# A change to a kernel

A Trainium2 kernel in raw Bass. Each change is traced through the code before it is run; then its result is given, and at the end why.

## The inputs

From the reference program:

~~~python
D_MODEL = 1024
BATCH = 1
SEQ = 512
DEPTH = 2
GRID_W = 64
CTX_LEN = 256
HEAD_DIM = 64
MIX_HALF = D_MODEL // 2
N_MOD = 9
D_FF = ((8 * D_MODEL // 3 + 127) // 128) * 128
EPS = 1e-6
ROPE_THETA = 10000.0
NEG = -1e30
N_EVEN = (DEPTH + 1) // 2
N_ODD = DEPTH // 2
A_HEADS = MIX_HALF // HEAD_DIM
A_KV_HEADS = A_HEADS // 4
WINDOW = 128
A_BLOCK = 128
A_W = A_HEADS * HEAD_DIM
A_KV = A_KV_HEADS * HEAD_DIM
B_GROUPS = MIX_HALF // HEAD_DIM
B_CHUNK = 128
B_W = B_GROUPS * HEAD_DIM
EVEN_SPLIT = [A_W, A_W + A_KV, A_W + 2 * A_KV, A_W + 2 * A_KV + B_W]
EVEN_IN = A_W + 2 * A_KV + 2 * B_W
EVEN_MIX = A_W + B_W
POOL_WINDOWS = (2, 4, 8, 16)
C_GROUPS = len(POOL_WINDOWS)
C_W = MIX_HALF
C_GROUP_W = C_W // C_GROUPS
D_HEADS = MIX_HALF // HEAD_DIM
D_W = D_HEADS * HEAD_DIM
NA_ROWS = 8
NA_COLS = 16
ODD_SPLIT = [C_W, C_W + D_W, C_W + 2 * D_W]
ODD_IN = C_W + 3 * D_W
ODD_MIX = C_W + D_W
DEPTH_2 = 1
HEAD_DIM_2 = 128
DN_HEADS = D_MODEL // 256
CONV_WIDTH = 4
CHUNK = 64
def setup_inputs(seed=0):
    out = dict(first_inputs(seed))
    for name, value in second_inputs(seed + 1).items():
        if name != "x":
            out[name + "_2"] = value
    return out
def setup_inputs(seed=0):
    import zlib
    import numpy as np
    out = dict(_drawn_inputs(seed))
    spreads = {}
    factors = {'ctx': 2.836,
     'a_q_gain': 8.0,
     'a_k_gain': 8.0,
     'a_sink': 8.0,
     'b_v_gain': 7.67,
     'b_bias': 3.44,
     'c_scale': 2.851,
     'd_q_gain': 8.0,
     'd_k_gain': 8.0,
     'd_rpb': 8.0,
     'norm_w_2': 5.685,
     'dn_dt_bias_2': 8.0,
     'dn_norm_w_2': 8.0,
     'q_norm_w_2': 8.0,
     'k_norm_w_2': 8.0}
    for name, (base, spread) in spreads.items():
        noise = np.random.default_rng([zlib.crc32(name.encode()), seed]).standard_normal(out[name].shape)
        drawn = base * np.exp(spread * noise) if base else spread * noise
        out[name] = jnp.asarray(drawn.astype(out[name].dtype))
    for name, factor in factors.items():
        out[name] = (out[name] * factor).astype(out[name].dtype)
    return out
~~~

## The kernel

This version passes the check below. Parts that the changes do not touch are left out, as marked.

~~~python
import concourse.bass as bass
from concourse import mybir
import math
import numpy as np
from contextlib import ExitStack
P = 128
D = 1024
KD = D // P
TX, TC = 512, 256
T = TX + TC
TZ = T + 2
ZROW = T + 64
# ... lines 13 to 24 left out
UNIT = WMAX // 2
UNITS = 7
HF = TX - P
# ... lines 28 to 44 left out
        self.name, self.tiles, self.chunks, self.mode = name, tiles, chunks, mode
# ... lines 46 to 62 left out
        self.first = k == 0 and stage.name.endswith("up0")
        self.made = (3, 4, 2) if k == 1 and stage.name.endswith("up0") else (0, 1, 2)
        self.order = (0, 1, 2, 3, 4, 6, 5) if self.first else tuple(range(UNITS))
def plan():
    stages = []
    for f in range(4):
        for i, (_, pairs) in enumerate(PARTS[f]):
# ... lines 70 to 79 left out
    second = [Stage("dn_in", 12, KD, "x"), Stage("dn_z", 4, KD, "x"), Stage("gates_dn", 8, KD, "x")]
# ... lines 81 to 86 left out
def stream(stages):
    ada = Stage("ada", ADA_START, 2, "own_x")
    tiles, mods = [], {}
# ... lines 90 to 101 left out
    for _ in range(ADA_START):
# ... lines 103 to 113 left out
def build(nc, t):
    f32, f32r = mybir.dt.float32, mybir.dt.float32r
    ALU, ACT, AX = mybir.AluOpType, mybir.ActivationFunctionType, mybir.AxisListType
    STAGES = plan()
    ST = {s.name: s for s in STAGES}
    TILES, ADA, MODS = stream(STAGES)
    PROD, NTILES = TILES[ADA_START:], len(TILES)
    ctx = ExitStack()
    with ctx:
        place = {"at": (nc.sbuf_base + 63) // 64 * 64}
# ... lines 124 to 127 left out
        def sb(name, at, shape, dt=f32):
            return nc.alloc_sbuf_tensor_at(name, [P] + list(shape), dt, offset=at)
# ... lines 130 to 136 left out
        FM_AT = region(words(5, UNIT))
        R_SIZE = 24 * words(T)
        R_AT = region(R_SIZE)
        SCR_AT = region(words(4, T))
# ... lines 141 to 153 left out
        ident = small("ident", [P])
# ... lines 155 to 162 left out
        ZQ_AT = region(words(4, P))
# ... lines 164 to 169 left out
        nmx = small("nmx", [4])
# ... lines 171 to 176 left out
        psum = ctx.enter_context(nc.psum_tensor("psum", [P, 4096], f32))
# ... lines 178 to 196 left out
        assert behind_last + words(D + ROW) <= hid_at and behind + words(D + ROW) <= R_AT + words(23, T)
        assert ZL_AT == ZH_AT + words(KD, ZROW)
        fgate = sb("fgate", SCR_AT, [2, FW])
        fup = sb("fup", SCR_AT + words(2, ROW), [2, FW])
        assert 4 * ROW <= 3 * T
        s_u = sb("s_u", SCR_AT + words(3, T), [FW])
        xin = sb("xin", ZH_AT, [6, D])
        adaw = sb("adaw", R_AT, [12, 1024])
        xsq = sb("xsq", SCR_AT, [2, D])
        rf = sb("rf", R_AT + words(23, T), [T])
        ev = sb("ev", R_AT, [15, T])
        e2 = R_AT + words(15, T)
# ... lines 209 to 214 left out
        assert e3 + words(6, 512) <= R_AT + words(23, T)
        epart = sb("epart", e3 + words(2, TX), [TX])
        esq = sb("esq", e3 + words(3, TX), [2, T])
# ... lines 218 to 227 stand in the diff
        er = sb("er", SCR_AT + words(4, 640) + words(3, P), [108])
        nsinks = sb("nsinks", SCR_AT + words(4, 640) + words(3, P) + words(112), [8])
        assert 4 * 640 + 3 * P + 120 <= 4 * T
        ox = sb("ox", R_AT, [8, TX])
        okv = sb("okv", R_AT + words(8, TX), [8, T])
        pcnt = sb("pcnt", R_AT + words(8, TX) + words(5, T), [4, TX])
        o2 = R_AT + words(8, TX) + words(8, T)
# ... lines 235 to 245 left out
        assert o3 + words(3, PADP) + words(4, P) + words(80) <= R_AT + words(23, T)
        assert 2 * 512 <= 3 * PADP
        od_s = sb("od_s", SCR_AT, [3, 512])
        osq = sb("osq", SCR_AT + words(2, T), [2, T])
        DW = TX + 4
        dn = sb("dn", R_AT, [12, DW])
# ... lines 252 to 298 left out
        def S(name):
            if name not in made:
                made[name] = ctx.enter_context(nc.semaphore(name))
            return made[name]
        raw_loaded = [S(f"raw_loaded{c}") if c % 2 == 0 else S(f"ada_loaded{c}") for c in range(2 * NRAW)]
        w_hi, w_lo, tile_done, drained = S("w_hi"), S("w_lo"), S("tile_done"), S("drained")
# ... lines 305 to 314 left out
        DUOS = []
        READS, COPIES = [0], [0]
        for tile in PROD:
            if isinstance(tile, Pair):
# ... lines 319 to 322 left out
                tile.waits = [[] for _ in range(UNITS)]
                if tile.first:
                    tile.banks, tile.sums_free = {0: 4, 1: 3, 2: 2, 3: 5, 4: 6, 6: 7, 5: 4}, banks.pop(0)
                    assert banks.pop(1) == tile.sums_free
                    tile.waits[5].append((snapped, copied + 1))
                    free = {2: (f_read, read + 1), 3: (f_read, read + 2), 5: (f_read, read + 3), 6: (f_read, read + 5),
                            7: (f_read, read + 6), 4: (f_gate, 3 * s + 2)}
                else:
                    a, b, c = (2, 3, 1) if odd else (4, 5, 0)
                    tile.banks = {0: a, 1: b, 2: a, 3: b, 4: a, 6: a, 5: c}
                    for step, sem, count in ((2, snapped, copied + 1), (3, snapped, copied + 2), (4, snapped, copied + 3),
                                             (6, f_read, read + 2)):
                        tile.waits[step].append((sem, count))
                    free = {a: (f_read, read + 4), b: (f_read, read + 1), c: (f_read, read + 3)}
                for step, bank in sorted(tile.banks.items()):
                    if bank in banks:
                        tile.waits[step].append(banks.pop(bank))
# ... lines 340 to 358 left out
            if tile.n in DR:
                last_in[slot] = (drained, DR[tile.n])
# ... lines 361 to 374 left out
        class Load:
# ... lines 376 to 383 left out
            def lo(self, a=0, b=None):
# ... lines 385 to 414 left out
        SPLITS, OWN, SUMS_AT = {}, {}, {}
# ... lines 416 to 430 left out
        for at in [(PROD[0].n, 0), (PROD[1].n, 0)]:
# ... lines 432 to 453 left out
        for n, beside in MODS.items():
# ... lines 455 to 461 left out
        def all_drained(stage):
            return DR[stage.n[-1]]
# ... lines 464 to 556 left out
        def chunk_products(stage, n, q, xh, xl):
            at = TILES[n].slot * stage.pitch
            hi, lo = hi_of(n), lo_of(n)
# ... lines 560 to 596 left out
        def act_tiles(act, stage, use=None):
# ... lines 598 to 742 left out
        EVEN, ODD, GROUPS = (5, UNITS + 1), (0, 3), ((5, 7), (2, 5), (0, 2))
# ... lines 744 to 749 left out
        def z_forms(act, k, c):
            raw_form, scale = forms(c // 2)[0], norm_scale(k)
            first, second = (EVEN, ODD)[c % 2]
# ... lines 753 to 756 left out
        def z_shifts(pool, k, c):
            layer, kind = NORM_SHIFT[k]
            raw_form = forms(c // 2)[0]
            first, second = (EVEN, ODD)[c % 2]
# ... lines 761 to 840 left out
        def norm_logs(act, k):
            act.wait_ge(n_sum, k + 1)
            at = norm_first(k)
            nc.scalar.activation(rf[:, at:T], psum[:, NPS[k] + at:NPS[k] + T], ACT.Ln,
                                 bias=eps_c[:, 0:1], scale=1.0 / D).then_inc(n_sd, 1)
# ... lines 846 to 855 left out
        def beside(pe, k, q):
# ... lines 857 to 876 left out
        def norm_act(act, k, tokens, scale, bias):
            act.wait_ge(n_sum, k + 1)
            nc.scalar.activation(ncol[:, 0:tokens // P], psum[:, NSUM:NSUM + tokens // P], ACT.Sqrt,
                                 bias=eps_c[:, 0:1], scale=1.0 / D).then_inc(n_sd, 1)
            act.wait_ge(mod_done, MOD_OF_NORM[k])
            for c in range(KD):
                act.wait_ge(n_t, c + 1)
                nc.scalar.activation(scr[:, c % 2, 0:tokens], scr[:, c % 2, 0:tokens], ACT.Identity,
                                     bias=bias(c, 0), scale=scale(c, 0)).then_inc(n_zf, 1)
# ... lines 886 to 963 left out
        def formed_act(act, f, up, pairs):
            for k, n in enumerate(up.n):
# ... lines 966 to 999 left out
                nc.scalar.activation(fgate[:, 1, 0:HF], fgate[:, 1, 0:HF], ACT.Silu,
                                     bias=fgate[:, 1, HF:HF + 1]).then_inc(f_silu, 1)
# ... lines 1002 to 1006 left out
                nc.scalar.activation(fgate[:, 0, TC:HF], fgate[:, 0, TC:HF], ACT.Silu,
                                     bias=fgate[:, 0, HF:HF + 1]).then_inc(silu_done, 1)
# ... lines 1009 to 1017 left out
        def formed_dve(dve, f, up, pairs):
            late = []
            for k, n in enumerate(up.n):
# ... lines 1021 to 1056 left out
                else:
                    own = [4, 5, 6] if OWN[n] or before.first else [2, 3, 4, 5, 6]
# ... lines 1059 to 1171 left out
        def ffn_act(act, f):
# ... lines 1173 to 1175 left out
            for up, down, pairs in ffn_parts(f):
                def silu(n, j):
# ... lines 1178 to 1186 left out
                    else:
                        act.wait_ge(gate_scaled, pairs + j // 2 + 1)
                        for g, _, _, a in up.parts:
                            part = to[:, a:a + (TX, TC)[g]]
                            last = nc.scalar.activation(part, part, ACT.Silu,
                                                        bias=gshift[:, j // 2 % 2, g:g + 1])
# ... lines 1193 to 1254 left out
        def link(eng, name, ins):
            chain[name] = chain.get(name, 0) + 1
            ins.then_inc(S(name + "_chain"), 1)
            eng.wait_ge(S(name + "_chain"), chain[name])
# ... lines 1259 to 1490 left out
        def head_roots(act, gr):
            act.wait_ge(hn_mm, gr.items[-1].k + 1)
            nc.scalar.activation(gr.rr[:, 0, 0:gr.total], psum[:, gr.sums:gr.sums + gr.total], ACT.Sqrt,
                                 bias=eps_c[:, 0:1], scale=gr.mean).then_inc(hn_sd, 1)
# ... lines 1495 to 1524 left out
        at_qk, at_s, at_e, at_p, at_t, at_pc, at_pv, at_o = [S("att_" + x) for x in
            ("scores", "scores_read", "exp", "probs", "transposed", "probs_t", "pv", "out")]
        O0, PT0 = 3072, 2048
        class Unit:
            def __init__(self, keys, segs, vals, out, s, pt):
                self.keys, self.segs, self.vals, self.out, self.s, self.pt = keys, segs, vals, out, s, pt
            def scores(self, c, w):
                return psum[:, 1024 + c:1024 + c + w]
            def probs(self, c, w):
                return self.s[:, self.i % 2, c:c + w]
# ... lines 1535 to 1545 left out
        def att_pe(pe, name, fill):
            us = units[name]
            for i in range(len(us) + 2):
                if i < len(us):
                    u = us[i]
                    if i >= 1:
                        pe.wait_ge(at_s, u.u)
                    for q, k, c, w in u.keys:
                        last = nc.tensor.matmul(u.scores(c, w), q, k, start=True, stop=True)
                    last.then_inc(at_qk, 1)
                if 1 <= i < len(us) + 1:
                    u = us[i - 1]
                    pe.wait_ge(at_p, u.u + 1)
                    if u.i >= 1:
                        pe.wait_ge(at_pc, u.u)
# ... lines 1561 to 1563 left out
                    last.then_inc(at_t, 1)
                if i > 1:
                    u = us[i - 2]
                    pe.wait_ge(at_pc, u.u + 1)
                    if u.i >= 1:
                        pe.wait_ge(at_o, u.u)
# ... lines 1570 to 1572 left out
                    last.then_inc(at_pv, 1)
                fill(att_fills(name)[i])
        def att_act(act, name, fill):
            us = units[name]
            for i in range(len(us) + 2):
                if 1 <= i < len(us) + 1:
                    u = us[i - 1]
                    act.wait_ge(at_t, u.u + 1)
                    if u.i >= 2:
                        act.wait_ge(at_pv, u.u - 1)
                    nc.scalar.activation(u.pt[:, u.u % 2, 0:len(u.vals) * P],
                                         psum[:, PT0:PT0 + len(u.vals) * P], ACT.Copy).then_inc(at_pc, 1)
                if i < len(us):
                    u = us[i]
                    w, k = len(u.vals) * P, u.u % 4
                    act.wait_ge(at_s, u.u + 1)
                    nc.scalar.activation(u.probs(0, w), u.probs(0, w), ACT.Exp, bias=nmx[:, k:k + 1],
                                         accum_out=rsum[:, k:k + 1]).then_inc(at_e, 1)
                fill(att_fills(name)[i])
        def att_dve(dve, name, fill, settle):
            us = units[name]
            def scale_scores(u):
                w, k = len(u.vals) * P, u.u % 4
                dve.wait_ge(at_qk, u.u + 1)
                if u.i > 1:
                    dve.wait_ge(at_t, u.u - 1)
# ... lines 1599 to 1602 left out
                link(dve, "dve", nc.vector.reduce_max(nmx[:, k:k + 1], u.probs(0, w), AX.X))
                nc.vector.tensor_scalar(nmx[:, k:k + 1], nmx[:, k:k + 1], -1.0, None, ALU.mult).then_inc(at_s, 1)
            def divide(u):
                w, k = len(u.vals) * P, u.u % 4
                dve.wait_ge(at_e, u.u + 1)
                link(dve, "dve", nc.vector.reciprocal(rinv[:, k:k + 1], rsum[:, k:k + 1]))
                nc.vector.tensor_scalar(u.probs(0, w), u.probs(0, w), rinv[:, k:k + 1], None,
                                        ALU.mult).then_inc(at_p, 1)
            for i in range(len(us) + 2):
# ... lines 1612 to 1615 left out
                if i < len(us):
                    divide(us[i])
                if i > 1:
                    u = us[i - 2]
                    dve.wait_ge(at_pv, u.u + 1)
                    nc.vector.tensor_copy(u.out, u.output()).then_inc(at_o, 1)
        ev_loaded, ev_mask_in = consts, S("masks_loaded")
        EV_IN = 16 * len(const_loads) + 48
        EQ, EU, EO = ST["ev_qkv"], ST["ev_uv"], ST["ev_out"]
        e_sq, e_sum, e_root, e_r, e_spr, e_kn, e_rot, e_part, e_rope = [S("ev_" + x) for x in
            ("sq", "sum", "root", "r", "spread", "k_normed", "rotated", "rot_parts", "roped")]
# ... lines 1627 to 1638 stand in the diff
            def __init__(self, *stages):
                self.units = [(s, k, q) for s in stages for k in range(s.tiles) for q in range(s.chunks)]
                self.at, self.late = 0, []
# ... lines 1642 to 1652 left out
        def even_pool(pool):
            pool.wait_ge(tile_done, done(EQ.n[0] - 1))
            pool.dma_start(ropea[:], t["c_ropea"]).then_inc(ev_loaded, 16)
            pool.dma_start(wst[:], t["wst"]).then_inc(ev_loaded, 16)
# ... lines 1657 to 1702 stand in the diff
        DRAIN, CUBE, TANH, GELU = at(-3, 0), at(-2, 1), at(-2, 2), at(-1, 3)
        VV_SQUARE, VV_GAIN, VV_SUM = [{i: k for i, k in x.items() if k < 4} for x in (at(-1, 3), at(0, 4), at(1, 5))]
        VV_ROOT = 15
        VV_STEPS = {16 + a: a for a in range(6)}
        MIX_STEPS = {34 + s: s for s in range(12)}
        CAT_ROWS = [QROW, QROW + 1, QROW + 2, UROW, UROW + 1, UROW + 2, UROW + 3, QROW + 3]
# ... lines 1709 to 1715 stand in the diff
                last = token_sums(c, sq[:, a * P:(a + 1) * P], pick)
            last.then_inc(sem, 1)
        def qk_sums(pe, i):
            pe.wait_ge(e_sq, i + 1)
            if i:
                pe.wait_ge(e_root, i)
            if i < 2:
                item_sums(pe, KROW + i, 6 * i, sel64[:, 18:19], e_sum, esq[:, i % 2])
# ... lines 1724 to 1730 left out
        def qk_square(act, i):
            row = KROW + i if i < 2 else QROW + i - 2
            act.wait_ge(drained, DR[EQ.n[row]])
            if i >= 2:
                act.wait_ge(e_sum, i - 1)
            nc.scalar.activation(esq[:, i % 2], ev[:, row, :], ACT.Square).then_inc(e_sq, 1)
        def qk_root(act, i):
            act.wait_ge(e_sum, i + 1)
            if i < 2:
                nc.scalar.activation(er[:, 6 * i:6 * i + 6], psum[:, E_SUM + 6 * i:E_SUM + 6 * i + 6], ACT.Sqrt,
                                     bias=eps_c[:, 0:1], scale=1.0 / 64).then_inc(e_root, 1)
            else:
                c = 12 * i - 12
                nc.scalar.activation(er[:, c:c + 12], psum[:, E_SUM + c:E_SUM + c + 12], ACT.Sqrt,
                                     bias=eps_c[:, 2:3], scale=1.0).then_inc(e_root, 1)
# ... lines 1746 to 1753 left out
        def k_spread(pe, i):
            pe.wait_ge(e_r, i + 1)
            if i:
                pe.wait_ge(e_kn, i)
# ... lines 1758 to 1762 left out
        def k_norm(dve, i):
            dve.wait_ge(e_spr, i + 1)
            nc.vector.scalar_tensor_tensor(ev[:, KROW + i, :], ev[:, KROW + i, :], cols[:, AK:AK + 1],
                                           psum[:, E_SPR:E_SPR + T], ALU.mult, ALU.mult).then_inc(e_kn, 1)
        ROTATIONS = [QROW, KROW, KROW + 1, QROW + 1, QROW + 2, QROW + 3]
        def rotate(pe, j):
            row = ROTATIONS[j]
            if row < 2:
                pe.wait_ge(e_kn, row + 1)
            else:
                pe.wait_ge(drained, DR[EQ.n[row]])
# ... lines 1774 to 1779 left out
        def rope(dve, j):
# ... lines 1781 to 1784 left out
            if j:
                dve.wait_ge(e_rope, j)
            nc.vector.tensor_tensor(epart[:], psum[:, E_ROT:E_ROT + TX], sin, ALU.mult).then_inc(e_part, 1)
# ... lines 1788 to 1794 left out
            nc.vector.tensor_tensor(x, x, epart[:], ALU.add).then_inc(e_rope, 1)
        def chunks_pe(pe, run, count):
            for s, k, q in run.take(count, True):
                n = s.n[k]
                if q == 0:
                    weights_ready(pe, n)
                last = chunk_products(s, n, q, zh, zl)
                if q == s.chunks - 1:
                    last.then_inc(tile_done, 1)
        def beside_act(act, run, i, count):
            row = lambda k: ev[:, VVROW + k, :]
            if i in DRAIN:
                k = DRAIN[i]
                act.wait_ge(drained, DR[EU.n[k]])
                if k:
                    act.wait_ge(g_done, k)
                else:
                    act.wait_ge(v_tr, 1)
                nc.scalar.activation(gpart[:], row(k), ACT.Square).then_inc(g_sq, 1)
            if i in TANH:
                k = TANH[i]
                act.wait_ge(g_cube, k + 1)
                nc.scalar.activation(gpart[:], gpart[:], ACT.Tanh, scale=GELU_CUBE * GELU_IN).then_inc(g_tanh, 1)
            for s, k, q in run.take(count, True):
                if q == 0:
                    hi_beside(act, s.n[k])
            if i in VV_SQUARE:
                k = VV_SQUARE[i]
                act.wait_ge(g_done, k + 1)
                if k >= 2:
                    act.wait_ge(v_sum, k - 1)
                nc.scalar.activation(esq[:, k % 2], row(k), ACT.Square, scale=0.5).then_inc(v_sq, 1)
            if i in VV_GAIN:
                k = VV_GAIN[i]
                nc.scalar.activation(row(k), row(k), ACT.Copy, scale=cols[:, BV + k:BV + k + 1]).then_inc(v_gained, 1)
            if i == VV_ROOT:
                act.wait_ge(v_sum, 4)
                nc.scalar.activation(vr[:], psum[:, E_SUM + 64:E_SUM + 112], ACT.Sqrt,
                                     bias=eps_c[:, 0:1], scale=1.0 / 64).then_inc(e_root, 1)
        def beside_dve(dve, run, i, count):
            row = lambda k: ev[:, VVROW + k, :]
            if i in DRAIN:
                k = DRAIN[i]
                drain_row(dve, EU, EU.n[k], ev[:, VVROW + k])
            if i in GELU:
                k = GELU[i]
                dve.wait_ge(g_tanh, k + 1)
                nc.vector.scalar_tensor_tensor(row(k), gpart[:], 1.0, row(k), ALU.add, ALU.mult).then_inc(g_done, 1)
            if i in CUBE:
                k = CUBE[i]
                dve.wait_ge(g_sq, k + 1)
                nc.vector.scalar_tensor_tensor(gpart[:], gpart[:], 1.0 / GELU_CUBE, row(k),
                                               ALU.add, ALU.mult).then_inc(g_cube, 1)
            for s, k, q in run.take(count, True):
                if q == 0:
                    lo_beside(dve, s.n[k])
            if i == VV_ROOT + 1:
                dve.wait_ge(e_root, 7)
                link(dve, "dve", nc.vector.reciprocal(vr[:], vr[:]))
                nc.vector.tensor_scalar(vr[:], vr[:], 0.5, None, ALU.mult).then_inc(e_r, 1)
# ... lines 1855 to 1863 left out
        def vv_rows_dve(dve, a):
            dve.wait_ge(e_r, 7)
            dve.wait_ge(vv_tr, a + 1)
            by_head = lambda ap: ap.rearrange("p (m h d) -> p m h d", m=4, h=2)
            r = vr[:].rearrange("p (m a h) -> p a m h", m=4, a=6)[:, a]
            nc.vector.tensor_tensor(by_head(vvt[:, a, :]), by_head(psum[:, E_MIX:E_MIX + 512]),
                                    r.unsqueeze(3).to_broadcast([P, 4, 2, 64]), ALU.mult).then_inc(vv_cp, 1)
# ... lines 1871 to 1883 left out
        def mix_dve(dve, s):
            a, first = s % 6, s // 6 * 2
            mix = psum[:, E_MIX:E_MIX + 256].rearrange("p (m n) -> p m n", m=2)
            dve.wait_ge(mx_mm, s + 1)
            link(dve, "dve", nc.vector.tensor_tensor(mb[:], mix, bbias[:, first:first + 2], ALU.add))
            u = ev[:, UROW + first:UROW + first + 2, a * P:(a + 1) * P]
            nc.vector.scalar_tensor_tensor(u, mb[:], 0.5, u, ALU.mult, ALU.mult).then_inc(mx_d, 1)
        CAT_PARTS = ((0, TX, TC), (TX, T, 0))
        def cat_hi(act, j):
            c, row = CAT_CHUNKS[j], CAT_ROWS[j]
            if row >= UROW:
                act.wait_ge(mx_d, 6 if c < 2 else 12)
            else:
                act.wait_ge(at_o, 12 * (c - 4) + 12)
            for s, e, to in CAT_PARTS:
                last = nc.scalar.activation(zh[:, c, to:to + e - s], ev[:, row, s:e], ACT.Copy)
            last.then_inc(ev_cat_hi, 1)
        def cat_lo(dve, j):
            c, row = CAT_CHUNKS[j], CAT_ROWS[j]
            dve.wait_ge(ev_cat_hi, j + 1)
            for s, e, to in CAT_PARTS:
                last = nc.vector.tensor_tensor(zl[:, c, to:to + e - s], ev[:, row, s:e],
                                               zh[:, c, to:to + e - s], ALU.subtract)
            last.then_inc(ev_cat_lo, 1)
        def even_pe(pe):
# ... lines 1909 to 1919 left out
            run = Along(EU)
            for turn in range(EV_TURNS):
                if turn == 0:
# ... lines 1923 to 1925 left out
                if turn == 1:
                    pe.wait_ge(e_kn, 2)
                    for a in range(6):
                        last = nc.tensor.transpose(psum[:, E_VT + a * P:E_VT + (a + 1) * P],
                                                   ev[:, VROW, a * P:(a + 1) * P], ident[:])
# ... lines 1931 to 1933 left out
                if turn == 2:
                    rotate(pe, 3)
                    qk_sums(pe, 5)
                if turn == 3:
                    rotate(pe, 4)
                if turn == 4:
# ... lines 1940 to 2005 stand in the diff
        def even_act(act):
            def along(n, k):
                if k == 0:
# ... lines 2009 to 2014 left out
            act_tiles(act, EQ, along)
            run = Along(EU)
            for turn in range(EV_TURNS):
# ... lines 2018 to 2058 stand in the diff
            def along(n, k):
                if k == 2:
                    dve.wait_ge(n_r, 2)
                    nc.vector.tensor_scalar(permqe[:], perm_a[:], cols[:, AQ:AQ + 1], None, ALU.mult).then_inc(e_perm, 1)
# ... lines 2063 to 2070 left out
            drain_to(dve, EQ, ev, norm=1, then=along)
            run = Along(EU)
            for turn in range(EV_TURNS):
                if turn == 0:
                    k_norm(dve, 1)
                rope(dve, turn + 1)
                if turn == 1:
                    dve.wait_ge(v_tr, 1)
                    for d in range(2):
                        last = nc.vector.tensor_copy(vdup[:, :, :, d, :], psum[:, E_VT:E_VT + T]
                                                     .rearrange("p (a g d) -> p a g d", a=6, g=2))
                    last.then_inc(v_cp, 1)
# ... lines 2083 to 2092 stand in the diff
                r = slice(u.k, u.k + 1)
                dve.wait_ge(at_sink, i + 1)
                link(dve, "dve", nc.vector.tensor_tensor(rsum[:, r], rsum[:, r], esink[:, r], ALU.add))
                link(dve, "dve", nc.vector.reciprocal(rinv[:, r], rsum[:, r]))
                nc.vector.tensor_scalar(u.probs(), u.probs(), rinv[:, r], None, ALU.mult).then_inc(at_p, 1)
            def maximum(i):
                u = EUNITS[i]
                m = nmx[:, u.k:u.k + 1]
# ... lines 2101 to 2124 stand in the diff
        OX, OKV0, OKV, OO = ST["od_in_x"], ST["od_in_kv0"], ST["od_in_kv"], ST["od_out"]
        od_loaded, OD_IN = consts, EV_IN + 32
        nb_in = [S("nb_or_swa_loaded0"), S("nb_or_swa_loaded1")]
        q_padded = S("odd_query_padded")
        pool_in, pool_mm, pool_cp = S("pooled"), S("pool_sum"), S("pool_copied")
        o_sq, o_sum, o_factors, o_rep, o_spr, o_kn, o_vals, o_cat_hi, o_cat_lo = [S("odd_" + x) for x in
            ("sq", "sum", "factors", "repeated", "spread", "k_normed", "values_turned", "cat_hi", "cat_lo")]
# ... lines 2132 to 2142 left out
        class OddUnit:
            def __init__(self, i):
                self.i, self.u, self.hd, self.n = i, total["u"] + i, i // 4, i % 4
                self.pair = i >= len(OD_CHUNKS) + 2
                self.second = i > len(OD_CHUNKS) + 2
# ... lines 2148 to 2150 left out
                if self.n < 3:
                    at, self.bias = self.n * P, nbias[:, self.hd % 2, 0:512]
                    self.keys = [(k[:, at:at + 256], 0, 256), (k[:, TX:T], 256, 256)]
                    tiles = (self.n, self.n + 1, 4, 5)
                else:
                    self.bias = nbias[:, self.hd % 2, 256:768]
                    self.keys = [(k[:, TX:T], 0, 256), (k[:, 0:P], 256, P), (k[:, 3 * P:TX], 256 + P, P)]
                    tiles = (4, 5, 0, 3)
# ... lines 2159 to 2167 left out
            def scores(self):
                at = O_S[self.pair and self.i % 2]
                return psum[:, at:at + 512]
            def probs(self):
                return od_s[:, self.i % 3, :]
# ... lines 2173 to 2203 left out
        def odd_pool(pool):
# ... lines 2205 to 2216 left out
            for hd in range(2, 8):
                pool.wait_ge(at_s, OU0 + 4 * (hd - 1))
# ... lines 2219 to 2231 left out
        def q_square(act, m):
            act.wait_ge(drained, DR[OX.n[4 + m]])
# ... lines 2234 to 2242 left out
        def k_square(act, m):
            act.wait_ge(drained, kv_done(m, 0))
# ... lines 2245 to 2260 left out
        def od_root(act, k):
# ... lines 2262 to 2265 left out
            nc.scalar.activation(f, psum[:, O_AUX:O_AUX + f.shape[-1]], ACT.Sqrt,
                                 bias=eps_c[:, 0:1], scale=1.0 / 64).then_inc(o_factors, 1)
# ... lines 2268 to 2270 left out
        def k_repeat(act, m):
            act.wait_ge(o_factors, factors(m + 1))
            nc.scalar.activation(osq[:, m % 2, :].rearrange("p (n d) -> p n d", n=12),
                                 od_factors(m + 1).unsqueeze(2).to_broadcast([P, 12, 64]),
                                 ACT.Copy).then_inc(o_rep, 1)
# ... lines 2276 to 2333 left out
        def odd_pe(pe):
# ... lines 2335 to 2365 left out
            def score(i):
                u = OUNITS[i]
                if i % 4 == 0:
                    pe.wait_ge(q_padded, 2 * u.m + 2)
                    pe.wait_ge(o_kn, 2 * u.m + 2)
                if i == len(OD_CHUNKS) + 3:
                    pe.wait_ge(drained, all_drained(OKV))
                if i:
                    pe.wait_ge(at_s, u.u - u.second)
                for k, c, w in u.keys:
                    last = nc.tensor.matmul(u.scores()[:, c:c + w], u.query, k, start=True, stop=True)
                last.then_inc(at_qk, 1)
            def transposes(i):
                u = OUNITS[i]
                pe.wait_ge(at_p, u.u + 1)
                if i:
                    pe.wait_ge(at_pc, u.u)
                for j in range(4):
                    last = nc.tensor.transpose(psum[:, O_PT + j * P:O_PT + (j + 1) * P],
                                               u.probs()[:, j * P:(j + 1) * P], ident[:])
                last.then_inc(at_t, 1)
            def values(i):
                pair = OUNITS[i:i + 2]
                pe.wait_ge(at_pc, pair[1].u + 1)
                if i % 8 == 0:
                    pe.wait_ge(o_vals, copied(pair[0].m, 1))
                if i:
                    pe.wait_ge(at_o, pair[0].u - 2 * pair[0].second)
                for j in range(4):
                    for u in pair:
                        last = nc.tensor.matmul(u.sums(), u.vals[j], od_pt[:, u.i % 2, j * P:(j + 1) * P],
                                                start=j == 0, stop=j == 3)
                last.then_inc(at_pv, 2)
# ... lines 2399 to 2482 left out
        def odd_dve(dve):
# ... lines 2484 to 2551 left out
            def divide(u):
                r = slice(u.k, u.k + 1)
                dve.wait_ge(at_e, u.u + 1)
                link(dve, "dve", nc.vector.reciprocal(rinv[:, r], rsum[:, r]))
                nc.vector.tensor_scalar(u.probs(), u.probs(), rinv[:, r], None, ALU.mult).then_inc(at_p, 1)
# ... lines 2557 to 2590 left out
        def along_pe(pe, run, count, then=None):
# ... lines 2592 to 2644 left out
        def bank(b, n=512):
# ... lines 2646 to 3126 left out
        for hd in range(4):
# ... lines 3128 to 3468 left out
        for first in heads:
# ... lines 3470 to 3496 left out
    j, at = i // 32, i % 32 * 16 + i // 32 * 4
# ... lines 3498 to 3503 left out
        lo, hi = np.clip(tok - w // 2, 0, TX), np.clip(tok + w - w // 2, 0, TX)
# ... lines 3505 to 3524 left out
    first = [0, 2, 1, 3]
# ... lines 3526 to 3537 left out
        for j, (at, pairs) in enumerate(PARTS[i]):
# ... lines 3539 to 3593 left out
~~~

## The check

Each version is built for the chip and then run in the instruction-level simulator with its race detector on. The run must end, and the outputs must be finite and agree with the reference within bounds. A version can fail by a data race, a semaphore race, a deadlock, NaN or inf, wrong values, a read of memory that it has not written, or a refusal by the build. The simulator fills memory that was never written with NaN and refuses most reads of bytes that still belong to an earlier tile. The race detector takes semaphore waits and drains, with what follows from them, as order. Queue order serves between TensorE's matmuls and transposes, except in the row-tile case below; on another engine it does not order a compute instruction's write after an earlier compute instruction's read, whatever the distance. It also counts as data races, when nothing orders them, two engines on one PSUM bank and 32-partition quadrant, reads included; two matmuls from different row tiles of one tiling mode into one bank and quadrant; and two Pool instructions in which different Q7 cores both read or both write the same 16 partitions, the cores being counted from each operand's start partition. A wait on an engine's compute instruction covers its earlier compute instructions. Most reads of SBUF or PSUM bytes last written under another tensor's name are refused, padding included.

## Change 1, to the kernel above

~~~diff
--- before.py
+++ after.py
@@ -218,10 +218,7 @@
         assert 3 * TX + 2 * T <= 6 * 512
         gpart = sb("gpart", R_AT + words(2, T), [T])
         mb = sb("mb", R_AT + words(2, T), [2, P])
-        zq = sb("zq", ZQ_AT, [4, P], f32r)
-        kh = sb("kh", FM_AT, [2, T], f32r)
-        kl = sb("kl", R_AT, [2, T], f32r)
-        ev_s = sb("ev_s", SCR_AT, [2, 640])
+        ev_s = [sb("ev_s", SCR_AT, [2, 640]), sb("ev_s_odd", FM_AT, [2, 640])]
         ev_pt = sb("ev_pt", SCR_AT + words(2, 640), [2, 640])
         ev_mask = sb("ev_mask", SCR_AT + words(4, 640), [2 * P])
         permqe = sb("permqe", SCR_AT + words(4, 640) + words(2, P), [P])
@@ -1627,12 +1624,11 @@
         e_perm, v_tr, v_cp, v_sq, v_sum, v_gained = [S(x) for x in
             ("ev_perm", "v_transposed", "v_copied", "vv_sq", "vv_sum", "vv_gained")]
         g_sq, g_cube, g_tanh, g_done = [S(x) for x in ("gelu_sq", "gelu_cube", "gelu_tanh", "gelu_done")]
-        at_sink, zq_lo = S("att_sink"), S("ev_query_lo")
-        ek_hi, eq_hi, ek_lo = e_sq, e_sq, e_kn
-        EK_HI, EQ_HI, EK_LO = 6, 9, 2
+        at_sink, ctx_done = S("att_sink"), S("ev_context_scores")
         vv_tr, vv_cp, mx_mm, mx_d, ev_cat_hi, ev_cat_lo = [S(x) for x in
             ("vv_transposed", "vv_copied", "mix_sum", "mix_done", "ev_cat_hi", "ev_cat_lo")]
-        E_SUM, E_SPR, E_ROT, E_VT, E_S, E_PT, E_OUT, E_MIX = 3584, 2048, 3072, 2048, 1024, 2048, 3072, 3584
+        E_SUM, E_SPR, E_ROT, E_VT, E_PT, E_OUT, E_MIX = 3584, 2048, 3072, 2048, 2560, 3200, 3584
+        E_CTX = 1536
         KROW, VROW, QROW, VVROW, UROW = 0, 2, 3, 7, 11
         GELU_CUBE, GELU_IN = 0.044715, math.sqrt(2 / math.pi)
         class Along:
@@ -1657,46 +1653,44 @@
             pool.dma_start(bbias[:], t["bbias"]).then_inc(ev_loaded, 16)
             pool.wait_ge(n_sum, 2)
             pool.dma_start(ev_mask[:], t["c_ev_mask"]).then_inc(ev_mask_in, 16)
-            for i, u in enumerate(EUNITS):
-                if i < 4:
-                    pool.wait_ge(eq_hi, EQ_HI)
-                else:
-                    pool.wait_ge(at_pc, i - 3)
-                nc.gpsimd.tensor_tensor(u.place[u.beside], u.query, u.place[u.r], ALU.subtract).then_inc(zq_lo, 1)
         class EvenUnit:
             def __init__(self, u, hd, n):
                 self.u, self.hd, self.n = u, hd, n
                 r = self.r = slice(hd % 2 * 64, hd % 2 * 64 + 64)
-                self.beside = slice(64 - r.start, 128 - r.start)
                 g, s = hd // 4, slice(n * P, (n + 1) * P)
-                self.place = zq[:, hd % 2 * 2 + n % 2, :]
                 lo, hi = (max(n - 1, 0), min(n + 1, 3)) if n < 4 else (0, -1)
                 self.local = (hi - lo + 1) * P
-                self.keys = [((kh[:, g, TX:T], kl[:, g, TX:T]), 256, 256)]
-                if self.local:
-                    near = slice(lo * P, (hi + 1) * P)
-                    self.keys.append(((kh[:, g, near], kl[:, g, near]), 512, self.local))
-                self.own_s = 1024 if u < SECOND_S or u % 2 else 0
+                ctx, near = ev[r, KROW + g, TX:T], ev[r, KROW + g, lo * P:(hi + 1) * P]
+                if hd % 2 == 0:
+                    self.c0, at = E_CTX + 256, E_CTX + 512
+                    self.keys = [(ctx, self.c0, 256)] + [(near, at, self.local)] * (n < 4)
+                else:
+                    self.c0 = at = E_CTX - (self.local if n < 4 else 384)
+                    self.keys = [(near, at, self.local), (ctx, E_CTX, 256)] if n < 4 else [(ctx, at, 256)]
                 self.masks, self.mask_pe = None, []
-                if u >= SECOND_S:
-                    self.mask_pe = [(512, 0)] * (0 < n < 4) + [(512 + (n > 0) * P + P, P)] * (n < 3)
+                if u >= MASK_PE:
+                    self.mask_pe = [(at, 0)] * (0 < n < 4) + [(at + (n > 0) * P + P, P)] * (n < 3)
                 elif n in (1, 2):
-                    self.masks = (self.scores(512, 3 * P).rearrange("p (a k) -> p a k", a=3)[:, 0:3:2, :],
+                    self.masks = (psum[:, at:at + 3 * P].rearrange("p (a k) -> p a k", a=3)[:, 0:3:2, :],
                                   ev_mask[:].rearrange("p (a k) -> p a k", a=2))
                 elif n < 4:
-                    self.masks = (self.scores(512 + (n == 0) * P, P), ev_mask[:, (n == 0) * P:(n == 0) * P + P])
-                tiles = [4, 5] + list(range(lo, hi + 1))
+                    self.masks = (psum[:, at + (n == 0) * P:at + (n == 0) * P + P],
+                                  ev_mask[:, (n == 0) * P:(n == 0) * P + P])
+                own = list(range(lo, hi + 1))
+                tiles = [4, 5] + own if hd % 2 == 0 else own + [4, 5]
                 self.vals = [vdup[:, x, g, hd % 2, :] for x in tiles]
-                self.c0, self.w, self.k = 256, len(tiles) * P, u % 4
+                self.w, self.k = len(tiles) * P, u % 4
                 self.factor = 12 + 12 * (hd // 2) + 2 * n + hd % 2
                 self.query, self.pair_out = ev[r, QROW + hd // 2, s], ev[:, QROW + hd // 2, s]
-            def scores(self, c, w):
-                return psum[:, self.own_s + c:self.own_s + c + w]
+            def scores(self):
+                return psum[:, self.c0:self.c0 + self.w]
             def probs(self):
-                return ev_s[:, self.u % 2, 0:self.w]
-        SECOND_S = 32
+                return ev_s[self.u // 2 % 2][:, self.u % 2, 0:self.w]
+        MASK_PE = 32
         EUNITS = [EvenUnit(12 * m + 2 * n + j, 2 * m + j, n) for m in range(4) for n in range(6) for j in range(2)]
+        EPAIRS = [EUNITS[i:i + 2] for i in range(0, len(EUNITS), 2)]
         NE = total["u"] = len(EUNITS)
+        NEP = len(EPAIRS)
         EV_TURNS = 5
         def at(first, later):
             return {(5 * k - 5 + later if k else first): k for k in range(8)}
@@ -1709,7 +1703,7 @@
         CAT_CHUNKS = [4, 5, 6, 0, 1, 2, 3, 7]
         CAT_STEPS = {31: 0, 33: 1, 38: 2, 42: 3, 44: 4, 47: 5, 48: 6}
         def chunks_at(i):
-            return (1, 2, 1, 2, 2)[(i - 1) % 5] if i else 2
+            return 0 if i > 31 else (1, 2, 1, 2, 2)[(i - 1) % 5] if i else 2
         def item_sums(pe, row, at, pick, sem, sq):
             for a in range(6):
                 c = E_SUM + at + a * pick.shape[-1]
@@ -1940,66 +1934,69 @@
                     rotate(pe, 5)
                 chunks_pe(pe, run, 3)
             pe.wait_ge(v_cp, 1)
-            pe.wait_ge(ek_lo, EK_LO + 2)
+            pe.wait_ge(e_rope, 6)
             pe.wait_ge(drained, all_drained(EQ))
             pe.wait_ge(ev_mask_in, 16)
-            def score(i):
-                u = EUNITS[i]
-                pe.wait_ge(zq_lo, i + 1)
-                if i == SECOND_S:
-                    pe.wait_ge(drained, all_drained(EU))
-                elif i:
-                    pe.wait_ge(at_e, i if i < SECOND_S else i - 1)
-                for (k_hi, k_lo), c, w in u.keys:
-                    masks = u.mask_pe if c == 512 else []
-                    nc.tensor.matmul(u.scores(c, w), u.place, k_hi, start=True, stop=False)
-                    last = nc.tensor.matmul(u.scores(c, w), u.place, k_lo, start=False, stop=not masks)
-                    for at, m in masks:
-                        last = nc.tensor.matmul(u.scores(at, P), ident[:], ev_mask[:, m:m + P], start=False,
-                                                stop=(at, m) == masks[-1])
-                last.then_inc(at_qk, 1)
-            def transposes(i):
-                u = EUNITS[i]
-                pe.wait_ge(at_p, i + 1)
-                if i >= 1:
-                    pe.wait_ge(at_pc, i)
+            def score(p):
+                pair = EPAIRS[p]
+                if p:
+                    pe.wait_ge(at_e, 2 * p)
+                for j in range(len(pair[0].keys)):
+                    for u in pair:
+                        k, c, w = u.keys[j]
+                        own = [c <= at < c + w for at, _ in u.mask_pe]
+                        if j and c == E_CTX:
+                            pe.wait_ge(ctx_done, p + 1)
+                        last = nc.tensor.matmul(psum[:, c:c + w], u.query, k, start=True, stop=not any(own))
+                        if j == 0 and u is pair[0]:
+                            last.then_inc(ctx_done, 1)
+                for u in pair:
+                    for at, m in u.mask_pe:
+                        last = nc.tensor.matmul(psum[:, at:at + P], ident[:], ev_mask[:, m:m + P], start=False,
+                                                stop=(at, m) == u.mask_pe[-1])
+                last.then_inc(at_qk, 2)
+            def transposes(u):
+                pe.wait_ge(at_p, u.u + 1)
+                if u.u >= 1:
+                    pe.wait_ge(at_pc, u.u)
                 for j in range(len(u.vals)):
+                    if j == 4 and u.u >= 2:
+                        pe.wait_ge(at_o, u.u // 2 * 2 - 2)
                     last = nc.tensor.transpose(psum[:, E_PT + j * P:E_PT + (j + 1) * P],
                                                u.probs()[:, j * P:(j + 1) * P], ident[:])
                 last.then_inc(at_t, 1)
-            def values(i):
-                pair = EUNITS[i:i + 2]
-                pe.wait_ge(at_pc, i + 2)
-                if i >= 2:
-                    pe.wait_ge(at_o, i)
-                tiles = len(pair[0].vals)
+            def values(pair):
+                first, second = pair
+                pe.wait_ge(at_pc, second.u + 1)
+                if first.u:
+                    pe.wait_ge(at_o, first.u)
+                tiles = len(first.vals)
                 for j in range(tiles):
                     for u in pair:
                         last = nc.tensor.matmul(psum[u.r, E_OUT:E_OUT + P], u.vals[j],
                                                 ev_pt[:, u.u % 2, j * P:(j + 1) * P],
                                                 start=j == 0, stop=j == tiles - 1)
                 last.then_inc(at_pv, 2)
-            for i in range(SECOND_S + 1):
-                score(i)
-                chunks_pe(pe, run, chunks_at(i))
+            def beside_units(i):
                 if i in VV_SUM:
                     vv_sums(pe, VV_SUM[i])
-                if i >= 3 and i % 2:
-                    values(i - 3)
-                if i >= 1:
-                    transposes(i - 1)
                 if i in VV_STEPS:
                     vv_rows_pe(pe, VV_STEPS[i])
-            score(SECOND_S + 1)
-            for i in range(SECOND_S + 1, NE + 2):
-                if i + 1 < NE:
-                    score(i + 1)
-                if i % 2:
-                    values(i - 3)
-                if i <= NE:
-                    transposes(i - 1)
                 if i in MIX_STEPS:
                     mix_pe(pe, MIX_STEPS[i])
+            for p in range(NEP + 2):
+                if p < NEP:
+                    score(p)
+                chunks_pe(pe, run, chunks_at(2 * p))
+                if p >= 2:
+                    values(EPAIRS[p - 2])
+                if 1 <= p <= NEP:
+                    transposes(EPAIRS[p - 1][0])
+                beside_units(2 * p)
+                chunks_pe(pe, run, chunks_at(2 * p + 1))
+                if 1 <= p <= NEP:
+                    transposes(EPAIRS[p - 1][1])
+                beside_units(2 * p + 1)
             def chunk_there(q):
                 pe.wait_ge(ev_cat_lo, CAT_CHUNKS.index(q) + 1)
             products(pe, EO, zh, zl, ready=chunk_there)
@@ -2018,41 +2015,29 @@
                 if turn < 3:
                     qk_root(act, turn + 3)
                 beside_act(act, run, turn - EV_TURNS, 3)
-                if turn in (2, 3):
-                    act.wait_ge(e_rope, turn)
-                    nc.scalar.activation(kh[:, turn - 2, :], ev[:, KROW + turn - 2, :], ACT.Copy).then_inc(ek_hi, 1)
-            def query_hi(i):
-                u = EUNITS[i]
-                return nc.scalar.activation(u.place[u.r], u.query, ACT.Copy)
-            act.wait_ge(e_rope, 6)
-            for i in range(4):
-                last = query_hi(i)
-            last.then_inc(eq_hi, 1)
-            for i in range(NE + 2):
-                if i < NE:
-                    u = EUNITS[i]
-                    act.wait_ge(at_s, i + 1)
-                    nc.scalar.activation(u.probs(), u.scores(u.c0, u.w), ACT.Exp, bias=nmx[:, u.k:u.k + 1],
+            def copy_turned(u):
+                act.wait_ge(at_t, u.u + 1)
+                if u.u >= 2:
+                    act.wait_ge(at_pv, u.u // 2 * 2)
+                nc.scalar.activation(ev_pt[:, u.u % 2, 0:u.w], psum[:, E_PT:E_PT + u.w], ACT.Copy).then_inc(at_pc, 1)
+            for p in range(NEP + 2):
+                for u in EPAIRS[p] if p < NEP else ():
+                    act.wait_ge(at_s, u.u + 1)
+                    nc.scalar.activation(u.probs(), u.scores(), ACT.Exp, bias=nmx[:, u.k:u.k + 1],
                                          scale=er[:, u.factor:u.factor + 1],
                                          accum_out=rsum[:, u.k:u.k + 1]).then_inc(at_e, 1)
                     nc.scalar.activation(esink[:, u.k:u.k + 1], cols[:, SINK + u.hd:SINK + u.hd + 1], ACT.Exp,
                                          bias=nmx[:, u.k:u.k + 1]).then_inc(at_sink, 1)
-                if 1 <= i < NE - 3:
-                    act.wait_ge(at_qk, i)
-                    query_hi(i + 3)
-                if 1 <= i <= NE:
-                    u = EUNITS[i - 1]
-                    act.wait_ge(at_t, i)
-                    if i >= 3:
-                        act.wait_ge(at_pv, (i - 1) // 2 * 2)
-                    nc.scalar.activation(ev_pt[:, u.u % 2, 0:u.w], psum[:, E_PT:E_PT + u.w], ACT.Copy).then_inc(at_pc, 1)
-                if i >= 3 and i % 2:
-                    u = EUNITS[i - 3]
-                    act.wait_ge(at_pv, i - 1)
+                if p >= 2:
+                    u = EPAIRS[p - 2][0]
+                    act.wait_ge(at_pv, u.u + 2)
                     nc.scalar.activation(u.pair_out, psum[:, E_OUT:E_OUT + P], ACT.Copy).then_inc(at_o, 2)
-                beside_act(act, run, i, chunks_at(i))
-                if i in CAT_STEPS:
-                    cat_hi(act, CAT_STEPS[i])
+                for i in (2 * p, 2 * p + 1):
+                    if 1 <= p <= NEP:
+                        copy_turned(EPAIRS[p - 1][i % 2])
+                    beside_act(act, run, i, chunks_at(i))
+                    if i in CAT_STEPS:
+                        cat_hi(act, CAT_STEPS[i])
             cat_hi(act, 7)
             form_act(act, 2, EO)
         def even_dve(dve):
@@ -2083,10 +2068,6 @@
                 if 1 <= turn <= 3:
                     qk_factor(dve, turn + 2)
                 beside_dve(dve, run, turn - EV_TURNS, 3)
-                if turn >= 3:
-                    g = turn - 3
-                    dve.wait_ge(ek_hi, EK_HI + g + 1)
-                    nc.vector.tensor_tensor(kl[:, g, :], ev[:, KROW + g, :], kh[:, g, :], ALU.subtract).then_inc(ek_lo, 1)
             dve.wait_ge(e_r, 6)
             def divide(i):
                 u = EUNITS[i]
@@ -2101,24 +2082,24 @@
                 dve.wait_ge(at_qk, i + 1)
                 if u.masks:
                     link(dve, "dve", nc.vector.tensor_tensor(u.masks[0], u.masks[0], u.masks[1], ALU.add))
-                link(dve, "dve", nc.vector.reduce_max(m, u.scores(u.c0, u.w), AX.X))
+                link(dve, "dve", nc.vector.reduce_max(m, u.scores(), AX.X))
                 nc.vector.tensor_scalar(m, m, er[:, 48 + u.factor:49 + u.factor], nsinks[:, u.hd:u.hd + 1],
                                         ALU.mult, ALU.min).then_inc(at_s, 1)
             dve.wait_ge(ev_mask_in, 16)
-            for i in range(NE + 2):
-                if SECOND_S <= i < NE:
-                    maximum(i)
-                if 1 <= i <= NE:
-                    divide(i - 1)
-                if i < SECOND_S:
-                    maximum(i)
-                if i - 1 in VV_STEPS:
-                    vv_rows_dve(dve, VV_STEPS[i - 1])
-                if i - 1 in MIX_STEPS:
-                    mix_dve(dve, MIX_STEPS[i - 1])
-                beside_dve(dve, run, i, chunks_at(i - 1) if i else 0)
-                if i - 1 in CAT_STEPS:
-                    cat_lo(dve, CAT_STEPS[i - 1])
+            for p in range(NEP + 2):
+                if p < NEP:
+                    maximum(2 * p)
+                    maximum(2 * p + 1)
+                for i in (2 * p, 2 * p + 1):
+                    if i - 1 in VV_STEPS:
+                        vv_rows_dve(dve, VV_STEPS[i - 1])
+                    if i - 1 in MIX_STEPS:
+                        mix_dve(dve, MIX_STEPS[i - 1])
+                    if p < NEP:
+                        divide(i)
+                    beside_dve(dve, run, i, chunks_at(i - 1) if i else 0)
+                    if i - 1 in CAT_STEPS:
+                        cat_lo(dve, CAT_STEPS[i - 1])
             cat_lo(dve, 7)
             dve.wait_ge(mod_done, 12)
             form_dve(dve, 2, EO, lambda c, g: mod[:, 0, 5, c, g:g + 1])
~~~

### Trace

1. Hunks in order.
- Buffers: `zq`, `kh` and `kl` go. `ev_s` becomes two tensors of [2, 640], at SCR_AT and FM_AT.
- Constants: `zq_lo`, `ek_hi`, `eq_hi` and `ek_lo` go and `ctx_done` comes. E_PT moves 2048 to 2560, E_OUT 3072 to 3200, and E_CTX = 1536 is new.
- Pool: the loop that formed the query's low part goes.
- `EvenUnit`: the keys are now f32 rows of `ev`, 64 partitions each. Score columns depend on head parity.
- `chunks_at` gives 0 past 31.
- PE: scores are issued by pair. Transposes get a wait on `at_o` at j == 4. The loop runs over 24 pairs.
- ACT: the hi copies go. Exps run in pairs, then the output copy, then the turned copies.
- DVE: the `kl` subtract goes. Two `maximum` calls run back to back, then the divides.

2. Does the removed split leave the keys intact? `kl` lay at R_AT, over `ev` rows 0 and 1, and nothing shown now overwrites them. The old products used all 128 partitions, with `u.place[u.r]` and `u.place[u.beside]` against one key column, so each key row holds the key on both halves. `ev[r, KROW + g, ...]` is therefore the right operand. Its last writers are `k_norm` and `rope`, and `pe.wait_ge(e_rope, 6)` stands before the first score.

3. PSUM map, with 512 columns to a bank.
- Even head, n = 0: context 1792..2047 (bank 3), near 2048..2303 (bank 4).
- Odd head, n = 0: near 1280..1535 (bank 2), context 1536..1791 (bank 3).
- n = 1: the odd near part starts at 1152, and the even one ends at 2432.
- n = 4 and 5: even at 1792..2047, odd at 1152..1407.
- Transposes run 2560..3199, so tile 4 (3072..3199) lies in bank 6. E_OUT 3200..3327 is also in bank 6.

4. Do the two row tiles meet in bank 3 on PE? The even context matmul is first and increments `ctx_done`. The odd context matmul is at j = 1 and has `pe.wait_ge(ctx_done, p + 1)`. At p = 0 the wait is for 1, at p = 21 for 22, with one increment per pair. For n = 4 and 5 the odd head uses bank 2. The next pair's even context comes after `at_e >= 2p`, which follows the previous pair's matmuls. PE is ordered here.

5. Do the masks on PE accumulate correctly? At u = 38 (n = 1), `at` = 2048 and the masks go to 2048 and 2304. The near matmul has stop=False and set the bits. For the odd head they go to 1152 and 1408, in bank 2. The later start in bank 3 clears only bank 3's bits, and the data there stays. The values are right.

6. Are the probability slots free? Unit 4 reuses unit 0's slot. Exp(4) waits for `at_s` 5, which follows `at_qk` 6 from score(2). PE issued that after transposes(0) and transposes(1) in its p = 1 trip, and a wait on PE covers those. `nmx`, `rsum` and `esink` with k = u % 4 are covered by DVE's earlier divide(u-4), which waited for `at_sink`. FM_AT formerly held `kh` of 1536 words, and 1280 fit. Its other users are in lines left out.

7. Do ACT and DVE meet on a score bank? For pair 0, DVE runs maximum(0), whose last instruction increments `at_s` to 1, and then maximum(1). That second call waits only for `dve.wait_ge(at_qk, 2)`, already met because score(0) adds 2 at once, and for DVE's own chain. ACT passes `act.wait_ge(at_s, 1)` and runs Exp(0) on `psum[:, 1792:2304]`, banks 3 and 4. DVE's reduce_max(1) reads `psum[:, 1280:1792]`, banks 2 and 3. Both are on bank 3, on all four quadrants. No DVE wait names `at_e` before divide(0), which comes after maximum(1). ACT's wait for `at_s` 1 does not cover maximum(1). Nothing orders the two reads. The Trainium skill's PSUM page says a ScalarE read with a VectorE read on one bank and quadrant collides even at disjoint columns, and the check counts reads.

8. Is that confined to the first pair? At p = 7 (m = 1, n = 1), Exp(14) reads 1792..2431 and maximum(15) reads 1152..1791, again sharing bank 3. For u >= 32 the mask add leaves DVE, but the reduce still reads bank 3. Only the pairs with n = 4 and 5 escape, since the odd head stays in bank 2. At p = 23 (n = 5) there is no overlap. So 16 of the 24 pairs have it.

9. Does the `at_o` wait guard bank 6? In the PE trip p = 2, values(pair 0) writes E_OUT, then transposes(unit 2) runs with n = 1 and 5 tiles. At j = 4 it waits for `at_o >= 2 // 2 * 2 - 2 = 0`, which is no wait. Its other waits are `at_p` 3 and `at_pc` 2. ACT's copy of `psum[:, E_OUT:E_OUT + P]` for pair 0 comes after `at_pv` 2 in ACT's trip 2, later than the second `at_pc`. So PE writes 3072..3199 in bank 6 while ACT may read 3200..3327 in it. For a middle unit, u = 14, the wait is for 12, while pair 6's copy brings 14. The second unit of a pair is ordered, because its `at_pc` wait comes after the copy on ACT. This is a second unordered pair.

10. Can the loops deadlock? Score(p) needs `at_e` 2p, from the previous ACT trip. Values(p-2) needs `at_pc` 2p-2, made in ACT's trip p-1 from PE's transposes of the same trip. The output copy of p-2 needs `at_pv` 2p-2 from the PE trip p, issued before the transposes that ACT's next copies need. DVE's divides follow the Exps, which need only the maximums. No cycle appears.

11. Do the projection chunks still all run? Before the attention five takes of 3, each cut off at its tile's end, give 14, then 2 at i = 0, and 8 per five steps up to i = 30, which gives 64 against 8 × 8 = 64 if EU has eight tiles of KD chunks, as the four UROW and four VVROW rows suggest. Cutting off at 31 loses nothing.

12. Weighing. Values, slots and counts hold. Two bank conflicts stand open: ACT against DVE on bank 3, met at the first pair and independent of schedule as far as ordering goes, and PE against ACT on bank 6 from unit 2. The first is met earlier. The forecast is a data race over a PSUM bank, reported at the Exp of unit 0 against the maximum of unit 1.

Verdict before the run: it fails with a data race (chance of passing: 4 in 100).

### Result

The version failed with a data race.

~~~text
PsumBankConflict: PSUM bank conflict (core 0): DVE READ(psum) and the earlier Activation READ(psum) both use PSUM bank 3, partitions 0-31, and nothing orders them: the earlier instruction is Activation instruction #200 and engine DVE is only synchronized with Activation instructions through #198.
Prior Instruction I-2078 : ACT Activation wait:S[att_scores_read]>=1 out=[dt.float32@ev_s_113_set:[[1280, 128], [1, 512]], dt.float32@rsum_76_set:[[4, 128], [1, 1]]] in=[dt.float32@psum_set+1792:[[4096, 128], [1, 512]], dt.float32@nmx_75_set:[[4, 128], [1, 1]], dt.float32@er_118_set+12:[[108, 128], [1, 1]], 0] func=ActivationFunctionType.Exp  update:S[att_exp]++1
Current Instruction I-7517 : DVE TensorReduce wait:S[dve_chain]>=60 out=[dt.float32@nmx_75_set+1:[[4, 128], [1, 1]]] in=[dt.float32@psum_set+1280:[[4096, 128], [1, 512]]] op=AluOpType.max axis=AxisListType.X  update:S[dve_chain]++1
~~~

## Trying a fix

Step 7 found it: I-2078 is Exp(0) after att_scores_read 1, and I-7517 is reduce_max(1) from 1280, both on bank 3. The repair can make each Exp wait for its pair's two maximums. Step 9's bank 6 gap needs the current at_o count.

~~~diff
--- before.py
+++ after.py
@@ -1962,5 +1962,5 @@
                 for j in range(len(u.vals)):
                     if j == 4 and u.u >= 2:
-                        pe.wait_ge(at_o, u.u // 2 * 2 - 2)
+                        pe.wait_ge(at_o, u.u // 2 * 2)
                     last = nc.tensor.transpose(psum[:, E_PT + j * P:E_PT + (j + 1) * P],
                                                u.probs()[:, j * P:(j + 1) * P], ident[:])
@@ -2023,5 +2023,5 @@
             for p in range(NEP + 2):
                 for u in EPAIRS[p] if p < NEP else ():
-                    act.wait_ge(at_s, u.u + 1)
+                    act.wait_ge(at_s, 2 * p + 2)
                     nc.scalar.activation(u.probs(), u.scores(), ACT.Exp, bias=nmx[:, u.k:u.k + 1],
                                          scale=er[:, u.factor:u.factor + 1],
~~~

Both maximums of a pair now precede its Exps, and score(p + 1) waits for those Exps, so the engines alternate on bank 3. For unit 2 the other wait becomes at_o 2, which pair 0's output copy supplies after at_pv 2, already issued on PE. Neither wait closes a cycle. The risk is a later fault that the first hid: the PE masks from unit 32 follow 64-row products, and left-out users of FM_AT or of the banks remain unseen. Chance of passing: 72 in 100.

The patched version passed the check.

The run confirms that the patched version passes the whole check; it was not run on a chip. It cures the fault. It gives up the overlap of a pair's first Exp with its second maximum, which the pairs with n = 4 and 5 could have kept, since they share no bank. The `at_o` line was not tested alone, so it is not proven that the check needs it. A DVE wait on `at_e` before the second maximum of a pair would also have ordered the two reads; it was not tried.

## Why change 1 failed

Two engines may not share a PSUM bank and quadrant without order, reads included: that rule comes from the stated check and the message. The Trainium skill's PSUM page measures error 1004 and mostly wrong data for a ScalarE read with a VectorE read. A chip would be harmed when the two overlap in time (not run).

The old kernel held the next unit's scores behind `at_e` below unit 32. From there `own_s` alternated between 1024 and 0, which put neighbouring units in different banks.

The trace in hindsight. The forecast was right. Step 7 decided it.

No other fault was reported after the patch.

Step 9's second fault is real by the printed code, though no run reported it. The failing version waits for `at_o` 0 at unit 2 and 12 at unit 14. The patched version waits for 2 and 14, through `u.u // 2 * 2`, so it does not have it.

Step 11 rested on a guess that EU has eight tiles, and step 6 left FM_AT's other users unseen. The failing result settles neither. The patched version keeps both, which makes those doubts unlikely in the simulator.

To carry over. When two engines work on ranges that meet in one PSUM bank and quadrant, check that a wait orders one engine's access before the other's, in either direction, even when both only read disjoint columns. One semaphore increment that releases two such units gives no such order.
